# A change to a kernel

A Trainium2 kernel in Tile. Each change is traced through the code before it is run; then its result is given, and at the end why.

## The inputs

From the reference program:

~~~python
D_MODEL = 1024
BATCH = 1
SEQ = 256
DEPTH = 1
CHUNK = 64
N_META = 16
Q_BLOCK = 128
HEAD_DIM = 64
N_HEADS_FOX = 8
N_HEADS_SB = 8
WIDTH_FOX = N_HEADS_FOX * HEAD_DIM
WIDTH_SB = N_HEADS_SB * HEAD_DIM
D_FF = 2816
CONV_WIDTH = 3
EPS = 1e-6
SPLIT_SIZES = (WIDTH_FOX, WIDTH_FOX, WIDTH_FOX, N_HEADS_FOX,
               WIDTH_SB, WIDTH_SB, WIDTH_SB, D_MODEL, D_MODEL)
PROJ_WIDTH = sum(SPLIT_SIZES)
SPLIT_POINTS = tuple(sum(SPLIT_SIZES[:i + 1]) for i in range(len(SPLIT_SIZES) - 1))
PLE_DIM = 256
N_DIFF_HEADS = 8
DIFF_HEAD_DIM = 64
DIFF_V_DIM = 2 * DIFF_HEAD_DIM
N_RET_HEADS = 4
RET_KEY_DIM = 128
RET_VAL_DIM = 2 * RET_KEY_DIM
D_FF_2 = 4 * D_MODEL
RET_CHUNK = 128
DIFF_QK_W = N_DIFF_HEADS * 2 * DIFF_HEAD_DIM
DIFF_V_W = N_DIFF_HEADS * DIFF_V_DIM
RET_QK_W = N_RET_HEADS * RET_KEY_DIM
RET_V_W = N_RET_HEADS * RET_VAL_DIM
D_IN = sum(IN_SPLITS)
_drawn_inputs = setup_inputs
def setup_inputs(seed=0):
    out = dict(first_inputs(seed))
    for name, value in second_inputs(seed + 1).items():
        if name != "x":
            out[name + "_2"] = value
    return out
def setup_inputs(seed=0):
    import zlib
    import numpy as np
    out = dict(_drawn_inputs(seed))
    spreads = {}
    factors = {'conv_b': 3.039,
     'g_mix_2': 5.298,
     'lam_q1_2': 200.0,
     'lam_k1_2': 5.993,
     'lam_q2_2': 40.84,
     'lam_k2_2': 23.877,
     'g_diff_sub_2': 190.3,
     'g_ret_sub_2': 37.996,
     'g_mlp_2': 13.837,
     'g_ple_2': 200.0,
     'w_ple_gate_2': 31.568,
     'p_2': 8.0,
     'w_ple_2': 8.0}
    for name, (base, spread) in spreads.items():
        noise = np.random.default_rng([zlib.crc32(name.encode()), seed]).standard_normal(out[name].shape)
        drawn = base * np.exp(spread * noise) if base else spread * noise
        out[name] = __import__('jax').numpy.asarray(drawn.astype(out[name].dtype))
    for name, factor in factors.items():
        out[name] = (out[name] * factor).astype(out[name].dtype)
    return out
~~~

## The kernel

This version passes the check below. Parts that the changes do not touch are left out, as marked.

~~~python
from contextlib import ExitStack
import numpy as np
import concourse.bass as bass
import concourse.bass_isa as bass_isa
import concourse.tile as tile
from concourse import mybir
from concourse._compat import with_exitstack
F32 = mybir.dt.float32
F32R = mybir.dt.float32r
BF16 = mybir.dt.bfloat16
AF = mybir.ActivationFunctionType
ALU = mybir.AluOpType
AX = mybir.AxisListType
PSUM = bass.MemoryType.PSUM
P = 128
D = 1024
KD = D // P
L1 = 272
T0 = 14
NQ = L1 - T0
N2 = 256
FF1 = 2816
KF1 = FF1 // P
FF2 = 4096
KF2 = FF2 // P
EPS = 1e-6
NEG = -1.0e30
BIG = 2.0 ** 120
LAM_INIT = 0.2
SLAB = 8 * 264
SIGMOID = "sigmoid_and_others"
EXP_LN = "natural_log_exp_and_others"
AHEAD = 2
RAW = 5
WARM = 10
TOK1 = ((0, 128), (128, 128), (256, 16))
TOKQ = ((0, 86), (86, 86), (172, 86))
TOK2 = ((0, 128), (128, 128))
def f32(ap):
    return ap.bitcast(F32)
class Weights:
    def __init__(self, nc, raw, hi, lo, plan):
        self.nc, self.rawp, self.hip, self.lop = nc, raw, hi, lo
        self.plan = plan
        self.raw, self.parts = {}, {}
        self.loaded = 0
        self.units = 0
        self.todo = []
        self.at = 0
        self.share = self.lows = 0
    def load(self, upto):
        while self.loaded < min(upto, 2 * len(self.plan)):
            i, half = divmod(self.loaded, 2)
            src, nk, ncol = self.plan[i]
            k0, k1 = (nk // 2, nk) if half else (0, nk // 2)
            t = self.rawp.tile([P, SLAB // 2], F32, tag="raw", name="raw")
            v = t[:, :(k1 - k0) * ncol].rearrange("p (k c) -> p k c", k=k1 - k0)
            self.nc.sync.dma_start(v, src[k0 * P:k1 * P, :].rearrange("(k p) c -> p k c", p=P))
            self.raw[self.loaded] = t
            self.loaded += 1
    def split_unit(self):
        i, half = divmod(self.units, 2)
        if i >= len(self.plan):
            return
        _, nk, ncol = self.plan[i]
        if half == 0:
            self.parts[i] = (self.hip.tile([P, SLAB], F32R, tag="whi", name="whi"),
                             self.lop.tile([P, SLAB], F32R, tag="wlo", name="wlo"))
        hi, lo = self.parts[i]
        k0 = (nk // 2) * half
        k1 = nk if half else nk // 2
        a, b = k0 * ncol, k1 * ncol
        w = self.raw.pop(self.units)[:, :b - a]
        self.nc.scalar.activation(hi[:, a:b], w, AF.Copy)
        self.todo.append((lo[:, a:b], w, hi[:, a:b]))
        self.units += 1
    def finish(self, idle=False):
        for lo, w, hi in self.todo:
            self.lows += 1
            idle = idle or self.share and self.lows % self.share == 0
            eng = self.nc.gpsimd if idle else self.nc.vector
            eng.tensor_tensor(lo, w, f32(hi), ALU.subtract)
        self.todo = []
        self.load(self.units + RAW)
    def start(self, n=None):
        lead = self.units - 2 * self.at
        for _ in range(min(2 * AHEAD - lead, n or (2 if lead < 2 else 1))):
            self.split_unit()
    def pump(self, n=None):
        self.start(n)
        self.finish()
    def next(self):
        i = self.at
        while self.units < 2 * (i + 1):
            self.split_unit()
            self.finish()
        self.at = i + 1
        _, nk, ncol = self.plan[i]
        hi, lo = self.parts.pop(i)
        return (hi[:, :nk * ncol].rearrange("p (k c) -> p k c", k=nk),
                lo[:, :nk * ncol].rearrange("p (k c) -> p k c", k=nk))
class Side:
    def __init__(self):
        self.evacs, self.first = [], []
        self.active, self.queue = [], []
        self.clock = 0
        self.due = 0
    def add(self, gen, gap=2.0):
        self.queue.append((gen, gap))
    @staticmethod
    def step(gens):
        keep = []
        for g in gens:
            try:
                next(g)
                keep.append(g)
            except StopIteration:
                pass
        return keep
    def evac(self):
        self.first = self.step(self.first)
        keep = []
        for stage, g in sorted(self.evacs, key=lambda e: e[0]):
            if self.step([g]):
                keep.append((stage + 1, g))
        self.evacs = keep
    def tick(self):
        self.clock += 1
        self.active = self.step(self.active)
        if self.queue and self.clock >= self.due:
            g, gap = self.queue.pop(0)
            self.due = max(self.due + gap, self.clock + gap - 0.75)
            self.active += self.step([g])
    def flush(self):
        while self.evacs:
            self.evac()
    def drain(self):
        while self.queue or self.active:
            self.tick()
# ... lines 140 to 144 left out
):
    nc = tc.nc
    ctx.enter_context(tc.manual_schedule())
    cp = ctx.enter_context(tc.tile_pool(name="const", bufs=1))
    up = ctx.enter_context(tc.tile_pool(name="act", bufs=1))
    rawp = ctx.enter_context(tc.tile_pool(name="rawp", bufs=RAW))
    hip = ctx.enter_context(tc.tile_pool(name="hip", bufs=3))
    lop = ctx.enter_context(tc.tile_pool(name="lop", bufs=3))
    tp = ctx.enter_context(tc.tile_pool(name="tmp", bufs=2))
    sp = ctx.enter_context(tc.tile_pool(name="small", bufs=2))
    mmp = ctx.enter_context(tc.tile_pool(name="mm", bufs=4, space=PSUM))
    atp = ctx.enter_context(tc.tile_pool(name="at", bufs=4, space=PSUM))
    V, A, T, G = nc.vector, nc.scalar, nc.tensor, nc.gpsimd
    w_in, w_in_2 = w_in[0], w_in_2[0]
    plan = []
    def cols(w, c0, n, k0=0, nk=KD):
        plan.append((w[k0 * P:(k0 + nk) * P, c0:c0 + n], nk, n))
    def all_cols(w, c0, width, step=256, nk=KD):
        for c in range(c0, c0 + width, step):
            cols(w, c, step, 0, nk)
    cols(w_in, 1024, 256)
    cols(w_in, 1280, 264)
# ... lines 167 to 195 left out
    all_cols(w_ple_gate[0], 0, D)
    ws = Weights(nc, rawp, hip, lop, plan)
    side = Side()
    def unit(tag, dtype=F32, shape=(P, KD, N2)):
        return up.tile(list(shape), dtype, tag=tag, name=tag)
    tab = cp.tile([P, 256], F32, name="tab")
# ... lines 202 to 204 left out
    gc = cp.tile([P, 256], F32, name="gc")
# ... lines 206 to 209 left out
    A.dma_start(htok[0:16, 0, :], meta)
    nc.sync.dma_start(htok[16:128, 0, :half], x0[0:112, :half])
    A.dma_start(htok[:, 1, :half], x0[112:240, :half])
    nc.sync.dma_start(tab, table[:, 0:256])
    nc.sync.dma_start(grow[0:32, 0, :], norm_gains[0].rearrange("a (k p) -> (a k) p", p=P))
    A.dma_start(htok2[0:16, :], x0[240:256, :])
    ws.load(1)
    nc.sync.dma_start(htok[16:128, 0, half:], x0[0:112, half:])
    A.dma_start(htok[:, 1, half:], x0[112:240, half:])
    ws.load(RAW)
    A.preload_act_table_set(EXP_LN)
    for r0, ap in ((0, g_mix[0]), (8, g_diff[0]), (9, g_ret[0].rearrange("h (a p) -> (h a p)", p=P)),
                   (17, g_mlp[0]), (25, g_ple[0]), (33, g_final)):
# ... lines 223 to 230 left out
    dist = cp.tile([P, 384], F32, name="dist")
    G.dma_start(dist, table[:, 1092:1476])
    bf = cp.tile([8, 1], F32, name="bf")
    G.dma_start(bf, b_forget.rearrange("a h -> h a"))
    lamv = cp.tile([1, 4, 64], F32, name="lamv")
    for i, ap in enumerate((lam_q1, lam_q2, lam_k1, lam_k2)):
        G.dma_start(lamv[:, i, :], ap)
    ones = cp.tile([P, P], F32, name="ones")
    nones = cp.tile([P, P], F32, name="nones")
    trir = cp.tile([P, P], F32R, name="trir")
    ss0 = cp.tile([P, 3], F32, name="ss0")
    epsc = cp.tile([P, 1], F32, name="epsc")
    ccol = cp.tile([P, 3, 8], F32, name="ccol")
    identb = cp.tile([P, P], BF16, name="identb")
    maskb = cp.tile([P, 2, 418], BF16, name="maskb")
# ... lines 246 to 252 left out
    def bank(pool, tag):
        return pool.tile([P, 512], F32, tag=tag, name=tag)
    def at():
        return bank(atp, "at")
    def mm():
        return bank(mmp, "mm")
    def mul(o, a, b):
        V.tensor_tensor(o, a, b, ALU.mult)
    def add(o, a, b):
        V.tensor_tensor(o, a, b, ALU.add)
    def stt(o, a, s, b, op0=ALU.mult, op1=ALU.mult):
        V.scalar_tensor_tensor(out=o, in0=a, scalar=s, in1=b, op0=op0, op1=op1)
    def split(hi, lo, src):
        A.activation(hi, src, AF.Copy)
        V.tensor_tensor(lo, src, f32(hi), ALU.subtract)
    def split_gain(hi, lo, src, g):
        A.activation(hi, src, AF.Identity, scale=g)
        stt(lo, src, g, f32(hi), ALU.mult, ALU.subtract)
    def mm3(ps, sh, sl, mh, ml, first, last, part=None):
        if part != 1:
            T.matmul(ps, sh, mh, start=first, stop=False)
            T.matmul(ps, sl, mh, start=False, stop=False)
        if part != 0:
            T.matmul(ps, sh, ml, start=False, stop=last)
    def feat_tile(ps, W, c, m, X, k, kx, s0, n, first, last, part=None):
        mm3(ps[:m, :n], W[0][:, k, c:c + m], W[1][:, k, c:c + m],
            X[0](kx)[:, s0:s0 + n], X[1](kx)[:, s0:s0 + n], first, last, part)
    def chunks(hi, lo):
        return (lambda k: hi[:, k, :]), (lambda k: lo[:, k, :])
    def rstd_narrow(ss, rows, c, invn, cap=False):
        y0 = sp.tile([P, 16], F32, tag="ny", name="ny")[:rows, :c]
        t = sp.tile([P, 16], F32, tag="nt", name="nt")[:rows, :c]
        y = sp.tile([P, 16], F32, tag="nr", name="nr")[:rows, :c]
        hv = sp.tile([P, 16], F32, tag="nh", name="nh")[:rows, :c]
        if cap:
            v = sp.tile([P, 16], F32, tag="nv", name="nv")[:rows, :c]
            keep = sp.tile([P, 16], F32, tag="nk", name="nk")[:rows, :c]
            V.tensor_scalar(out=keep, in0=ss, scalar1=BIG, scalar2=None, op0=ALU.is_lt)
            V.tensor_scalar(out=v, in0=ss, scalar1=BIG, scalar2=invn, op0=ALU.min, op1=ALU.mult)
            V.tensor_scalar(out=v, in0=v, scalar1=EPS, scalar2=None, op0=ALU.add)
            low = sp.tile([P, 16], F32, tag="nl", name="nl")[:rows, :c]
            V.tensor_scalar(out=low, in0=v, scalar1=2.0 ** 60, scalar2=None, op0=ALU.is_le)
            stt(keep, low, 2.0 ** -32, keep, ALU.max, ALU.mult)
            stt(v, low, 2.0 ** -64, v, ALU.max, ALU.mult)
            A.activation(y0, v, AF.Ln)
            V.tensor_scalar(out=hv, in0=v, scalar1=-0.5, scalar2=None, op0=ALU.mult)
        else:
            A.activation(y0, ss, AF.Ln, bias=epsc[:rows, 0:1], scale=invn)
            V.tensor_scalar(out=hv, in0=ss, scalar1=-0.5 * invn, scalar2=-0.5 * EPS, op0=ALU.mult,
                            op1=ALU.add)
        A.activation(y0, y0, AF.Exp, scale=-0.5)
        if c <= 3:
            for i in range(c):
                stt(t[:, i:i + 1], y0[:, i:i + 1], y0[:, i:i + 1], hv[:, i:i + 1])
        else:
            mul(t, y0, y0)
            mul(t, t, hv)
        stt(y, t, 1.5, y0, ALU.add, ALU.mult)
        if cap:
            mul(y, y, keep)
        return y
    class Sums:
        def __init__(self, toks, count=KD, new=None, acc=False, early=False, mixed=False):
            self.toks, self.left, self.ps, self.new = toks, count, None, new or at
            self.acc, self.early, self.mixed, self.held = acc, early, mixed, None
        def tile(self, n):
            if self.acc and self.held is None:
                self.held = tp_tile("acc", n)
                return self.held
            return tp_tile("sq", n)
        def columns(self, sq):
            first = self.ps is None
            if first:
                self.ps = self.new()
            for i, (t0, n) in enumerate(self.toks):
                T.matmul(self.ps[:n, i:i + 1], sq[:, t0:t0 + n], ones[:, 0:1],
                         start=first and i == 0, stop=self.left == 0, skip_group_check=True)
        def add(self, sq):
            self.left -= 1
            if self.acc and self.left:
                if sq is not self.held:
                    eng = G if self.mixed and self.left % 2 else V
                    eng.tensor_tensor(self.held, self.held, sq, ALU.add)
                if self.left == 1 and self.early:
                    self.columns(self.held)
                return
            if self.acc and not self.early:
                self.columns(self.held)
            self.columns(sq)
        def rstd(self, invn=1.0 / D):
            rows = max(n for _, n in self.toks)
            n = len(self.toks)
            return rstd_narrow(self.ps[:rows, :n], rows, n, invn)
    def bcast(ps, y, toks):
        for i, (t0, n) in enumerate(toks):
            T.matmul(ps[:, t0:t0 + n], y[0:n, i:i + 1].to_broadcast([n, P]), ident[0:n, 0:n],
                     start=True, stop=True)
    def tp_tile(tag, n):
        if tag == "acc":
            return tp.tile([P, NQ], F32, tag="acc", name="acc", bufs=2)[:, :n]
        if n <= L1:
            return tp.tile([P, L1], F32, tag="s", name=tag, bufs=8)[:, :n]
        return tp.tile([P, 418], F32, tag="b", name=tag, bufs=7)[:, :n]
    def period(gen=None, finish=True):
        ws.start()
        side.evac()
        if gen is not None:
            side.evacs.append((0, gen))
        side.tick()
        if finish:
            ws.finish()
    def feat_tiles(slabs, X, s0, n):
        for _ in range(slabs):
            W = ws.next()
            for c in range(0, W[0].shape[2] - W[0].shape[2] % P, P):
                yield lambda ps, k, nk, part=None, W=W, c=c: feat_tile(
                    ps, W, c, P, X, k, k, s0, n, k == 0, k == nk - 1, part)
    def token_tiles(slabs, X):
        for _ in range(slabs):
            W = ws.next()
            for t in range(2):
                yield lambda ps, k, nk, part=None, W=W, ts=slice(t * P, (t + 1) * P): mm3(
                    ps[:, 0:256], X[0](k)[:, ts], X[1](k)[:, ts], W[0][:, k, :], W[1][:, k, :],
                    k == 0, k == nk - 1, part)
    def linear(tiles, nk, evac, wave=0, make=None, sums=None, after=None, settle=9, hold=0, pump=(2, 4)):
        j = 0
        if wave:
            for _ in range(settle):
                if side.evacs:
                    side.evac()
            got = [next(tiles) for _ in range(wave)]
            pss = [mm() for _ in got]
            sqs = []
            for k in range(nk):
                if make is not None:
                    sqs.append(make(k))
                for part in ((0, 1) if make is not None else (None,)):
                    for ps, f in zip(pss, got):
                        f(ps, k, nk, part)
                if sums is not None and k:
                    sums.add(sqs[k - 1])
                if make is None and k in pump:
                    ws.pump(1)
                if k == nk - 2:
                    side.flush()
            if sums is not None:
                sums.add(sqs[nk - 1])
            if after is not None:
                side.first = side.step([after])
            for ps in pss:
                side.evacs.append((0, evac(ps, j)))
                side.tick()
                j += 1
            if after is None:
                side.evac()
                ws.pump()
        for f in tiles:
            ps = mm()
            for k in range(nk):
                f(ps, k, nk)
                if k == 4 and side.first:
                    side.first = side.step(side.first)
            period(evac(ps, j), j + 1 != hold)
            j += 1
    def deep(groups, kall, X, n, evac, hold=False):
        side.flush()
        for g in range(groups):
            pss = [mm(), mm()]
            for k0 in range(0, kall, 8):
                W = ws.next()
                nk = min(8, kall - k0)
                for t in range(2):
                    for k in range(nk):
                        feat_tile(pss[t], W, t * P, P, X, k, k0 + k, 0, n,
                                  k0 + k == 0, k0 + k == kall - 1)
                    last = k0 + nk == kall
                    period(evac(pss[t], 2 * g + t) if last else None,
                           not hold or not last or 2 * g + t + 1 < 2 * groups)
    R = cp.tile([P, KD, NQ], F32, name="R")
    xh = unit("xh", F32R, (P, KD, L1))
    xl = unit("xl", F32R, (P, KD, L1))
    X1 = chunks(xh, xl)
    zb = cp.tile([P, 512], BF16, name="zb")
    V.memset(zb, 0.0)
    ps = mm()
    for _ in range(WARM):
# ... lines 439 to 445 left out
    T.transpose(gps[:, 0:32], grow[0:32, 0, :], ident[0:32, 0:32])
    A.activation(gc[:, 0:32], gps[:, 0:32], AF.Copy)
    def head_transpose(k):
        ps = at()
        ks = slice(k * P, (k + 1) * P)
        T.transpose(ps[:, 0:128], htok[:, 0, ks], ident)
        T.transpose(ps[:, 128:256], htok[:, 1, ks], ident)
        T.transpose(ps[:, 256:272], htok2[0:16, ks], ident[0:16, 0:16])
        return ps
    heads = {}
    junk = unit("u3", shape=(P, 2, D))
    def sumsq(o, src, acc):
        V.tensor_tensor_reduce(out=o, in0=src, in1=src, op0=ALU.mult, op1=ALU.add, scale=1.0,
                               scalar=0.0, accum_out=acc)
    sumsq(junk[0:16, 1], htok2[0:16, :], ss0[0:16, 2:3])
    def head_high(k):
        A.activation(xh[:, k, :], heads[k][:, 0:L1], AF.Identity, scale=gc[:, k:k + 1])
    def head_make(k):
        if k == 0:
# ... lines 465 to 469 left out
        if k + 1 < KD:
            head_high(k + 1)
        stt(xl[:, k, :], heads[k][:, 0:L1], gc[:, k:k + 1], f32(xh[:, k, :]), ALU.mult, ALU.subtract)
        A.activation(R[:, k, :], heads.pop(k)[:, T0:L1], AF.Copy)
        if k in (0, 4, 6):
            ws.split_unit()
        if k == 7:
            sumsq(junk[:, 1], htok[:, 1, :], ss0[:, 1:2])
            A.activation(junk[:, 0], htok[:, 0, :], AF.Square, accum_out=ss0[:, 0:1])
        if k in (1, 5, 7):
            ws.finish()
    rb = up.tile([P, L1], F32, tag="rbA", name="rb")
    rb8 = up.tile([P, NQ], F32, tag="rbB", name="rb8")
    def first_stats():
        y = rstd_narrow(ss0, P, 3, 1.0 / D)
        yield
        ps = at()
        bcast(ps, y, TOK1)
        A.activation(rb, ps[:, :L1], AF.Copy)
        A.activation(rb8, ps[:, T0:L1], AF.Copy, scale=0.125)
    def set_up():
        A.activation(maskb.rearrange("p a c -> p (a c)"), mask32, AF.Copy)
        A.activation(identb, ident, AF.Copy)
        A.activation(trir, ntri, AF.Copy)
        ps = at()
        T.transpose(ps[:, 32:73], grow[0:41, 1, :], ident[0:41, 0:41])
        T.transpose(ps[:, 73:161], grow[0:88, 2, :], ident[0:88, 0:88])
        T.transpose(ps[:, 161:249], grow[0:88, 3, :], ident[0:88, 0:88])
        A.activation(gc[:, 32:249], ps[:, 32:249], AF.Copy)
        V.tensor_scalar(out=gc[:, 40:41], in0=gc[:, 40:41], scalar1=1.0 - LAM_INIT, scalar2=None,
                        op0=ALU.mult)
        yield
    nlam = cp.tile([P, 1], F32, name="nlam")
    def lam_task():
        t = sp.tile([1, 2, 64], F32, tag="lt", name="lt")
        s = sp.tile([1, 4], F32, tag="ls", name="ls")
        mul(t, lamv[:, 0:2, :], lamv[:, 2:4, :])
        V.tensor_reduce(out=s[:, 0:2], in_=t, axis=AX.X, op=ALU.add)
        A.activation(s[:, 0:2], s[:, 0:2], AF.Exp)
        V.tensor_tensor(s[:, 2:3], s[:, 1:2], s[:, 0:1], ALU.subtract)
        V.tensor_scalar(out=s[:, 3:4], in0=s[:, 2:3], scalar1=-LAM_INIT, scalar2=None, op0=ALU.add)
        yield
        ps = at()
        T.matmul(ps[:, 0:1], ones[0:1, :], s[0:1, 3:4], start=True, stop=True)
        V.tensor_copy(nlam, ps[:, 0:1])
    G_MIX, G_DIFF, G_RET, G_MLP, G_PLE, G_FIN = 32, 40, 41, 49, 57, 65
    CW, CB = (73, 117, 161), 205
    def g1(i):
        return gc[:, i:i + 1]
# ... lines 519 to 524 left out
    def ev_v(ps, c, fox):
        vf = tp_tile("vf", L1)
        mul(vf, ps[:, :L1], rb)
        yield
        pt = at()
# ... lines 530 to 534 left out
        if fox:
            A.activation(vext[:, :, 2 * c, 0:64], v[:, :, 0:64], AF.Copy)
            A.activation(vext[:, :, 2 * c + 1, 64:128], v[:, :, 64:128], AF.Copy)
            A.activation(vext2[:, 2 * c, 0:64], pt[0:16, 256:320], AF.Copy)
# ... lines 539 to 546 left out
        V.tensor_scalar(out=nx, in0=nx, scalar1=-1.0, scalar2=bf, op0=ALU.mult, op1=ALU.subtract)
        A.activation(t, nx, AF.Abs)
        A.activation(t, t, AF.Exp, scale=-1.0)
        A.activation(t, t, AF.Ln, bias=1.0)
        yield
        stt(nx, nx, 0.0, t, ALU.max, ALU.add)
        V.tensor_tensor_scan(out=t, data0=nx, data1=nx, initial=0.0, op0=ALU.add, op1=ALU.bypass)
# ... lines 554 to 560 left out
    def ev_k(k):
        def go(ps, c):
            mul(k[:, c, :], ps[:, :L1], rb)
            yield
        return go
    def ev_q(q, task, gap):
        def go(ps, c):
            mul(q[:, c, :], ps[:, :NQ], rb8)
            side.add(task(2 * c), gap)
            side.add(task(2 * c + 1), gap)
            yield
        return go
    def scores(S, m, k, q, c, r):
        T.matmul(S[:, 0:418], identb, maskb[:, m, :], start=True, stop=False, skip_group_check=True)
        k, q = k[r:r + 64, c, :], q[r:r + 64, c, :]
        T.matmul(S[:, 0:258], k[:, 0:128], q, start=False, stop=False, skip_group_check=True)
        T.matmul(S[:, 258:402], k[:, 128:256], q[:, 114:258], start=False, stop=False,
                 skip_group_check=True)
        T.matmul(S[0:16, 402:418], k[:, 256:272], q[:, 242:258], start=False, stop=True,
                 skip_group_check=True)
    pair = {}
    def fox(h):
        c, r = h // 2, 64 * (h % 2)
        S = at()
# ... lines 585 to 587 left out
        V.tensor_scalar(out=m, in0=S[:, 0:258], scalar1=ccol[:, 0, h:h + 1], scalar2=None, op0=ALU.add)
# ... lines 589 to 600 left out
        ps = at()
# ... lines 602 to 619 left out
    def sbk(h):
        c, r = h // 2, 64 * (h % 2)
        S = at()
# ... lines 623 to 626 left out
        A.activation(a, a, AF.Exp, scale=-1.0)
        A.activation(a, a, AF.Ln, bias=1.0)
        stt(a, S[:, 0:418], 0.0, a, ALU.max, ALU.add)
        ah, al = [tp.tile([P, 418], F32R, tag="b", name="sp", bufs=7) for _ in range(2)]
# ... lines 631 to 642 left out
        ps = pair["s"]
# ... lines 644 to 653 left out
    def va_phase():
        W = None
        for i in range(2):
            units = ws.units
            W = W2 = None
            if i == 0:
# ... lines 660 to 662 left out
                for k in range(KD):
                    head_make(k)
                    if k == 0:
                        W = ws.next()
# ... lines 667 to 675 left out
            else:
                W = ws.next()
# ... lines 678 to 682 left out
        ps = mm()
# ... lines 684 to 686 left out
    def at_offset(evac, j0):
        return lambda ps, j: evac(ps, j + j0)
# ... lines 689 to 699 left out
    def ev_gate(ps, j):
        mul((ga if j < 8 else gb)[:, j % 8, :], ps[:, :NQ], rbq)
        yield
# ... lines 703 to 705 left out
    def sigmoids():
        A.preload_act_table_set(SIGMOID)
        for g in (ga, gb):
            for k in range(0, KD, 2):
                A.activation(g[:, k:k + 2, :], g[:, k:k + 2, :], AF.Sigmoid)
                yield
        A.preload_act_table_set(EXP_LN)
    side.active += side.step([sigmoids()])
    def ev_fox(ps, j):
        mul(ga[:, j, :], ps[:, :NQ], ga[:, j, :])
        yield
# ... lines 717 to 719 left out
    def ev_mix(ps, j):
        t = tp_tile("t", NQ)
        mul(t, ps[:, :NQ], gb[:, j, :])
        add(t, t, ga[:, j, :])
        A.activation(xh[:, j, 0:NQ], t, AF.Copy)
        yield
        (G if j < 6 else V).tensor_tensor(xl[:, j, 0:NQ], t, f32(xh[:, j, 0:NQ]), ALU.subtract)
    OB = (lambda k: Oh[:, 4 + k, :]), (lambda k: Ol[:, 4 + k, :])
# ... lines 728 to 737 left out
    def ev_raw(n, sums):
        def go(ps, j):
            sq = sums.tile(n)
            A.activation(sq, ps[:, :n], AF.Square)
            A.activation(raw[:, j, 0:n], ps[:, :n], AF.Copy)
            yield
            sums.add(sq)
        return go
    def p_prep():
        for k in range(2):
            ps = at()
            for t in range(2):
                T.transpose(ps[:, t * P:(t + 1) * P], ptok[:, t, k * P:(k + 1) * P], ident)
            yield
            split(ph[:, k, :], pl[:, k, :], ps[:, 0:N2])
        yield
        for k in range(2):
            split(pwh[:, k, :], pwl[:, k, :], pwr[:, k, 0:768])
            yield
        split(pw[:, 4:6, :], pw[:, 6:8, :], pwr[:, :, 768:1024])
    side.add(p_prep())
    sm = Sums(TOKQ, acc=True, early=True)
    linear(feat_tiles(4, X1, 0, NQ), KD, ev_raw(NQ, sm), wave=3, hold=KD)
    side.drain()
    ple = unit("ple", shape=(P, 2, D))
    def residual(sums, after, toks, off, n, gout, gnext, fill):
# ... lines 764 to 775 left out
        def res(k):
            return R[:, k, off:off + n]
        def normed(k, eng):
            t = tp_tile("t", n)
            stt(t, raw[:, k, 0:n], g1(gout + k), pb[:, :n])
            eng.tensor_tensor(res(k), res(k), t, ALU.add)
        def high(k):
            A.activation(hi[:, k, 0:n], res(k), AF.Identity, scale=g1(gnext + k))
            sqs[k] = after.tile(n)
            A.activation(sqs[k], res(k), AF.Square)
# ... lines 786 to 803 left out
    def next_rstd(sums, n, dst, box, table=None):
        y = box["y"] = sums.rstd()
        if table is not None:
            A.preload_act_table_set(table)
        yield
        ps = at()
        bcast(ps, y, sums.toks)
        for d, s in dst:
            A.activation(d, ps[:, :n], AF.Copy, scale=s)
# ... lines 813 to 838 left out
    rb2 = up.tile([P, NQ], F32, tag="rbC", name="rb2")
    conv = {}
    def ev_conv(ps, j):
# ... lines 842 to 847 left out
        t = tp.tile([P, 418], F32, tag="b", name="cv", bufs=7)[:, :N2]
# ... lines 849 to 861 left out
    ws.share = 4
    linear(feat_tiles(KF1, X2, 0, NQ), KD, ev_conv, wave=3, make=make, sums=s1,
           after=next_rstd(s1, NQ, [(rb2, 1.0)], box))
    ws.share = 0
    raw = unit("u7", shape=(P, KD, NQ))
    sf = Sums(TOK2, acc=True, early=True)
    deep(4, KF1, (lambda k: fh[k // 8][:, k % 8, :], lambda k: fl[k // 8][:, k % 8, :]), N2,
         ev_raw(N2, sf), hold=True)
    A.preload_act_table_set(EXP_LN)
    sx = Sums(TOK2, acc=True, mixed=True)
    X3, make = residual(sf, sx, TOK2, 2, N2, 24, G_MIX, ple_filler(
        (pw[:, 4:6, :], pw[:, 6:8, :]), 768, ([], [((0, 1), 768, 256)], [])))
    Rx = R[:, :, 2:258]
    rb3 = up.tile([P, N2], F32, tag="rbA", name="rb3")
    rbn = up.tile([P, N2], F32, tag="rbB", name="rbn")
    rbk = up.tile([P, N2], F32, tag="rbC", name="rbk")
    q2 = unit("u0")
    k2 = unit("u1")
    va = unit("u2", shape=(P, 2, D))
    u3 = unit("u3")
    qr, kr = u3[:, 0:4, :], u3[:, 4:8, :]
    vr = unit("u4", shape=(P, 2, D))
    yr = unit("u7", shape=(P, 2, D))
    ya = None
    def ev_to(dst, scale, j0=0, task=None):
        def go(ps, j):
            mul(dst[:, j0 + j, :], ps[:, :N2], scale)
            if task is not None:
                side.add(task(j0 + j), 3.0)
            yield
        return go
    def ev_tokens(dst):
        def go(ps, j):
            c, t = divmod(j, 2)
            A.activation(dst[:, t, c * 256:(c + 1) * 256], ps[:, 0:256], AF.Identity,
                         scale=r3[:, t:t + 1])
            yield
        return go
    ssd = cp.tile([P, 16], F32, name="ssd")
    ssr = cp.tile([P, 8], F32, name="ssr")
    def diff(h):
        al = tp_tile("al", 384)
        A.activation(al, dist, AF.Copy, scale=float(2.0 ** -(h + 1)))
        S = [at(), at()]
        for a, b in ((0, 128), (128, 384)):
            for c in range(2):
                q, k = q2[64 * c:64 * c + 64, h, :], k2[64 * c:64 * c + 64, h, :]
                T.matmul(S[c][:, a:b], q[:, a:a + 128], k[:, 0:b - a], start=True, stop=True)
        yield
        nl = [tp_tile("nl", 384), tp_tile("nl", 384)]
        st = sp.tile([P, 8], F32, tag="st", name="st")
        for c in range(2):
            for t, (a, b) in enumerate(((0, 128), (128, 384))):
                i = 2 * c + t
                V.tensor_tensor_reduce(out=nl[c][:, a:b], in0=S[c][:, a:b], in1=al[:, a:b],
                                       op0=ALU.add, op1=ALU.min, scale=1.0, scalar=3.0e38,
                                       accum_out=st[:, i:i + 1])
                A.activation(nl[c][:, a:b], nl[c][:, a:b], AF.Exp, bias=st[:, i:i + 1], scale=-1.0,
                             accum_out=st[:, 4 + i:5 + i])
        yield
        rs = sp.tile([P, 4], F32, tag="rs", name="rs")
        V.reciprocal(rs, st[:, 4:8])
        V.tensor_scalar(out=rs[:, 2:4], in0=rs[:, 2:4], scalar1=nlam, scalar2=None, op0=ALU.mult)
        for t, (a, b) in enumerate(((0, 128), (128, 384))):
            V.tensor_scalar(out=nl[1][:, a:b], in0=nl[1][:, a:b], scalar1=rs[:, 2 + t:3 + t],
                            scalar2=None, op0=ALU.mult)
            stt(nl[0][:, a:b], nl[0][:, a:b], rs[:, t:t + 1], nl[1][:, a:b], ALU.mult, ALU.add)
        pt = at()
        for i in range(3):
            T.transpose(pt[:, i * P:(i + 1) * P], nl[0][:, i * P:(i + 1) * P], ident)
        yield
        aT = tp_tile("aT", 384)
        A.activation(aT, pt[:, 0:384], AF.Copy)
        ps = at()
        hs = slice(h * P, (h + 1) * P)
        T.matmul(ps[:, 0:128], aT[:, 0:128], va[:, 0, hs], start=True, stop=True)
        T.matmul(ps[:, 128:256], aT[:, 128:256], va[:, 0, hs], start=True, stop=False)
        T.matmul(ps[:, 128:256], aT[:, 256:384], va[:, 1, hs], start=False, stop=True)
        yield
        A.activation(ya[:, :, hs], ps[:, 0:256].rearrange("p (t c) -> p t c", t=2), AF.Copy)
        sq = tp_tile("sq", N2)
        V.tensor_scalar(out=sq, in0=ps[:, 0:256], scalar1=-2.0 ** 64, scalar2=2.0 ** 64, op0=ALU.max,
                        op1=ALU.min)
        yield
        for t in range(2):
            cs = slice(t * P, (t + 1) * P)
            A.activation(sq[:, cs], sq[:, cs], AF.Square, scale=2.0 ** -4,
                         accum_out=ssd[:, 2 * h + t:2 * h + t + 1])
    def scaled(y, r):
        for t in range(2):
            V.tensor_scalar(out=y[:, t, :], in0=y[:, t, :], scalar1=r[:, t:t + 1], scalar2=None,
                            op0=ALU.mult)
    def diff_norm():
        y = rstd_narrow(ssd, P, 16, 2.0, cap=True)
        yield
        ps = {}
# ... lines 958 to 968 left out
    def ret_norm():
        for _ in range(3):
            yield
        y = rstd_narrow(ssr, P, 8, 1.0 / 256)
        yield
        for k in range(KD):
            t = tp_tile("t", N2)
            A.activation(t, gr[:, k, :], AF.Sigmoid)
            mul(gr[:, k, :], gr[:, k, :], t)
            if k % 2:
                yield
        A.activation(gate_a, gate_a, AF.Sigmoid)
        ps = {}
        for i in range(6):
            if i < 4:
                scaled(yr[:, :, i * 256:(i + 1) * 256], y[:, 2 * i:2 * i + 2])
            if 0 < i < 5:
                ps[i] = at()
                for j in range(4):
                    e, t = divmod(j, 2)
                    c = (2 * i - 2 + e) * P
                    T.transpose(ps[i][:, j * P:(j + 1) * P], yr[:, t, c:c + P], ident)
            if i > 1:
                src = ps.pop(i - 1)
                for e in range(2):
                    k = 2 * i - 4 + e
                    t = tp_tile("t", N2)
                    stt(t, src[:, e * N2:(e + 1) * N2], g1(G_RET + k), gr[:, k, :])
                    split(yrh[:, k, :], yrl[:, k, :], t)
            yield
    def ret(h):
        dec = tp_tile("dec", 384)
        G.dma_start(dec, table[:, 1476 + 384 * h:1860 + 384 * h])
        S = at()
        T.matmul(S[:, 0:256], kr[:, h, 0:128], qr[:, h, :], start=True, stop=True)
        T.matmul(S[:, 256:384], kr[:, h, 128:256], qr[:, h, 128:256], start=True, stop=True)
        yield
        s = tp_tile("e", 418)[:, :384]
        mul(s, S[:, 0:384], dec)
        yield
        ps = at()
        vs = slice(h * 256, (h + 1) * 256)
        T.matmul(ps[:, 0:256], s[:, 0:128], vr[:, 0, vs], start=True, stop=True)
        T.matmul(ps[:, 256:512], s[:, 128:256], vr[:, 0, vs], start=True, stop=False)
        T.matmul(ps[:, 256:512], s[:, 256:384], vr[:, 1, vs], start=False, stop=True)
        yield
        A.activation(yr[:, :, vs], ps.rearrange("p (t c) -> p t c", t=2), AF.Copy)
        for t in range(2):
            A.activation(tp_tile("sq", N2), ps[:, t * N2:(t + 1) * N2], AF.Square,
                         accum_out=ssr[:, 2 * h + t:2 * h + t + 1])
        yield
    def ev_qk(ps, j):
        return ev_to(q2 if j < 2 else k2, rbn if j < 2 else rb3)(ps, j % 2)
    linear(feat_tiles(2, X3, 0, N2), KD, ev_qk, wave=3, make=make, sums=sx,
           after=next_rstd(sx, N2, [(rbn, -0.125), (rb3, 1.0), (rbk, 128.0 ** -0.5)], box))
    r3 = cp.tile([P, 2], F32, name="r3")
    V.tensor_copy(r3, box["y"])
    linear(token_tiles(4, X3), KD, ev_tokens(va))
    side.flush()
    ya = unit("u5", shape=(P, 2, D))
    side.add(diff(0), 3.0)
    side.add(diff(1), 3.0)
    for j in (2, 4, 6):
        linear(feat_tiles(1, X3, 0, N2), KD, ev_to(q2, rbn, j))
        linear(feat_tiles(1, X3, 0, N2), KD, ev_to(k2, rb3, j, diff))
    linear(feat_tiles(2, X3, 0, N2), KD, ev_to(qr, rb3))
    linear(feat_tiles(2, X3, 0, N2), KD, ev_to(kr, rbk))
    linear(token_tiles(4, X3), KD, ev_tokens(vr))
    side.flush()
    for h in range(4):
        side.add(ret(h))
    gr = unit("u6")
    linear(feat_tiles(4, X3, 0, N2), KD, ev_to(gr, rb3))
    yah = unit("u0", F32R)
    yal = unit("u1", F32R)
    gate_a = unit("u2")
    side.add(diff_norm(), 1.0)
    yrh = unit("u3", F32R)
    linear(feat_tiles(4, X3, 0, N2), KD, ev_to(gate_a, rb3))
    side.flush()
    side.drain()
    yrl = unit("u5", F32R)
    side.add(ret_norm(), 1.0)
    gate_r = unit("u4")
    linear(feat_tiles(4, X3, 0, N2), KD, ev_to(gate_r, rb3))
    side.flush()
    def ev_brd(ps, j):
        mul(gate_a[:, j, :], ps[:, :N2], gate_a[:, j, :])
        yield
    linear(feat_tiles(4, chunks(yah, yal), 0, N2), KD, ev_brd)
    side.drain()
    A.activation(gate_r, gate_r, AF.Sigmoid)
    A.preload_act_table_set(EXP_LN)
    mh = unit("xh", F32R, (P, KD, L1))
    ml = unit("xl", F32R, (P, KD, L1))
    def ev_brr(ps, j):
        t = tp_tile("t", NQ)[:, :N2]
        mul(t, ps[:, :N2], gate_r[:, j, :])
        add(t, t, gate_a[:, j, :])
        A.activation(mh[:, j, 0:N2], t, AF.Copy)
        yield
        V.tensor_tensor(ml[:, j, 0:N2], t, f32(mh[:, j, 0:N2]), ALU.subtract)
    linear(feat_tiles(4, chunks(yrh, yrl), 0, N2), KD, ev_brr)
    side.flush()
    xh = unit("u3", F32R)
    xl = unit("u5", F32R)
    def ev_x(hi, lo, scale, gain, sums, turn=None):
        def go(ps, j):
            r = Rx[:, j, :]
            if scale is None:
                add(r, ps[:, :N2], r)
            else:
                t = tp_tile("t", N2)
                mul(t, ps[:, :N2], scale)
                add(r, r, t)
            A.activation(hi[:, j, :], r, AF.Identity, scale=g1(gain + j))
            sq = sums.tile(N2)
            A.activation(sq, r, AF.Square)
            yield
            stt(lo[:, j, :], r, g1(gain + j), f32(hi[:, j, :]), ALU.mult, ALU.subtract)
            if turn is not None:
                turn(j, r)
            sums.add(sq)
        return go
    s2 = Sums(TOK2, acc=True)
    linear(feat_tiles(4, chunks(mh, ml), 0, N2), KD, ev_x(xh, xl, None, G_MLP, s2), wave=3)
    gh = [unit(f"u{i}", F32R) for i in (0, 1, 2, 4)]
    gl = [unit(f"u{i}", F32R) for i in (6, 7)]
    rbs = up.tile([P, N2], F32, tag="rbA", name="rbs")
    def ev_ff1(ps, j):
        t = tp_tile("t", NQ)[:, :N2]
        A.activation(t, ps[:, :N2], AF.Relu)
        hi, lo = gh[j // 8][:, j % 8, :], gl[j // 8][:, j % 8, :]
        mul(t, t, t)
        A.activation(hi, t, AF.Copy)
        yield
        V.tensor_tensor(lo, t, f32(hi), ALU.subtract)
    side.evac()
    gl += [unit(t, F32R, (P, KD, L1))[:, :, 0:N2] for t in ("xh", "xl")]
    linear(feat_tiles(16, chunks(xh, xl), 0, N2), KD, ev_ff1, wave=3, settle=0)
    side.flush()
    def square_rb():
        yield from next_rstd(s2, N2, [(rbs, 1.0)], box)
        mul(rbs, rbs, rbs)
    side.add(square_rb())
    xh2 = unit("u3", F32R)
    xl2 = unit("u5", F32R)
    ob = []
    def turn(j, r):
        if j == 0:
            ob.extend([at() for _ in range(4)])
        for t in range(2):
            T.transpose(ob[2 * t + j // 4][:, (j % 4) * P:(j % 4 + 1) * P], r[:, t * P:(t + 1) * P],
                        ident)
    s3 = Sums(TOK2, KD, mm, True)
    deep(4, KF2, (lambda k: gh[k // 8][:, k % 8, :], lambda k: gl[k // 8][:, k % 8, :]), N2,
         ev_x(xh2, xl2, rbs, G_PLE, s3, turn))
    side.evac()
    gfin = unit("u0", shape=(P, D))
    G.dma_start(gfin, g_final[None, :].to_broadcast([P, D]))
    yo = unit("u1", shape=(P, 2, D))
    ssp = cp.tile([P, 8], F32, name="ssp")
    def gate_rstd():
        box["y"] = s3.rstd()
        A.preload_act_table_set(SIGMOID)
        yield
    def ev_ple_gate(ps, j):
        c, t = divmod(j, 2)
        cs = slice(c * 256, (c + 1) * 256)
        g = tp_tile("t", N2)
        A.activation(g, ps[:, :N2], AF.Sigmoid, scale=box["y"][:, t:t + 1])
        if j == 7:
            A.preload_act_table_set(EXP_LN)
        yield
        mul(g, g, ple[:, t, cs])
        add(g, ob[2 * t + c // 2][:, (c % 2) * 256:(c % 2 + 1) * 256], g)
        yield
        sq = tp_tile("sq", N2)
        if j == 7:
            sumsq(sq, g, ssp[:, 4 * t + c:4 * t + c + 1])
        else:
            A.activation(sq, g, AF.Square, accum_out=ssp[:, 4 * t + c:4 * t + c + 1])
        mul(yo[:, t, cs], g, gfin[:, cs])
    linear(token_tiles(4, chunks(xh2, xl2)), KD, ev_ple_gate, wave=3, settle=0, after=gate_rstd())
    for _, gen in side.evacs:
        for _ in gen:
            pass
    ss = sp.tile([P, 2], F32, tag="sf", name="sf")
    V.tensor_reduce(out=ss, in_=ssp.rearrange("p (t c) -> p t c", t=2), axis=AX.X, op=ALU.add)
    y = rstd_narrow(ss, P, 2, 1.0 / D)
    for i in range(4):
        t, cs = i // 2, slice((i % 2) * 512, (i % 2 + 1) * 512)
        if i == 1:
            A.activation(yo[:, t, cs], yo[:, t, cs], AF.Copy, scale=y[:, t:t + 1])
        else:
            V.tensor_scalar(out=yo[:, t, cs], in0=yo[:, t, cs], scalar1=y[:, t:t + 1], scalar2=None,
                            op0=ALU.mult)
        nc.sync.dma_start(out[0, t * P:(t + 1) * P, cs], yo[:, t, cs])
def _table():
    p = np.arange(P, dtype=np.float64)[:, None]
    t = np.zeros((P, 3012), np.float64)
    t[:, 0:128] = np.eye(P)
    t[:, 128:256] = -(p >= np.arange(P)[None, :]).astype(np.float64)
    q = np.concatenate([np.arange(T0, L1), np.arange(128, L1), np.arange(256, L1)])[None, :]
    s = p + np.concatenate([np.zeros(258), np.full(144, 128.0), np.full(16, 256.0)])[None, :]
    t[:, 256:674] = np.where((s <= q) & (s < L1), 0.0, NEG)
    t[:, 674:1092] = np.where((s < q) & (s < L1), 0.0, NEG)
    d = np.concatenate([p - np.arange(128)[None, :], p + 128 - np.arange(256)[None, :]], axis=1)
    t[:, 1092:1476] = np.where(d >= 0, d, -NEG)
    for h in range(4):
        lg = np.log(1.0 - 2.0 ** (-5.0 - h))
        r = np.concatenate([np.arange(256)[None, :] - p, np.arange(128)[None, :] - p], axis=1)
        t[:, 1476 + 384 * h:1860 + 384 * h] = np.where(r >= 0, np.exp(lg * np.maximum(r, 0)), 0.0)
    return t.astype(np.float32)
_INS = ['x', 'meta_tokens', 'norm_gains', 'w_in', 'b_forget', 'w_o_fox', 'w_o_sb', 'w_out', 'w_up',
        'conv_w', 'conv_b', 'w_down', 'p_2', 'g_mix_2', 'w_in_2', 'lam_q1_2', 'lam_k1_2', 'lam_q2_2',
        'lam_k2_2', 'g_diff_sub_2', 'g_ret_sub_2', 'w_branch_diff_2', 'w_branch_ret_2', 'w_out_2',
        'g_mlp_2', 'w_ff1_2', 'w_ff2_2', 'g_ple_2', 'w_ple_gate_2', 'w_ple_2', 'g_final_2', 'table']
_OUTS = [((1, 256, 1024), 'float32')]
def kernel(**inputs):
    import concourse.bacc as _bacc
    import concourse.tile as _tile
    from concourse import mybir as _mybir
    from concourse.bass_utils import run_bass_kernel_spmd as _run
    inputs = dict(inputs, table=_table())
    nc = _bacc.Bacc("TRN2", target_bir_lowering=False, num_devices=1)
    arrays, args = {}, []
    for name in _INS:
        a = np.ascontiguousarray(inputs[name])
        arrays[f"in_{name}_dram"] = a
        args.append(nc.dram_tensor(f"in_{name}_dram", a.shape, _mybir.dt.from_np(a.dtype), kind="ExternalInput").ap())
    for i, (shape, dtype) in enumerate(_OUTS):
        dt = _mybir.dt.from_np(np.dtype(dtype))
        args.append(nc.dram_tensor(f"out_{i}_dram", shape, dt, kind="ExternalOutput").ap())
# ... lines 1203 to 1207 left out
~~~

## The check

Each version is built for the chip and then run in the instruction-level simulator with its race detector on. The run must end, and the outputs must be finite and agree with the reference within bounds. A version can fail by a data race, a semaphore race, a deadlock, NaN or inf, wrong values, a read of memory that it has not written, or a refusal by the build. The simulator fills memory that was never written with NaN and refuses most reads of bytes that still belong to an earlier tile. Tile gives a tile its slot at its first write; tiles of one tag take their slots in the order in which the code first writes them, while other ready work may be reordered; a deadlock over slots is found when the kernel is built.

## Change 1, to the kernel above

~~~diff
--- before.py
+++ after.py
@@ -36,6 +36,8 @@
 TOK1 = ((0, 128), (128, 128), (256, 16))
 TOKQ = ((0, 86), (86, 86), (172, 86))
 TOK2 = ((0, 128), (128, 128))
+BY_COLS = [(c, t) for c in range(4) for t in range(2)]
+GATES = BY_COLS[:4] + [(2, 0), (3, 0), (2, 1), (3, 1)]
 def f32(ap):
     return ap.bitcast(F32)
 class Weights:
@@ -367,13 +369,14 @@
             for c in range(0, W[0].shape[2] - W[0].shape[2] % P, P):
                 yield lambda ps, k, nk, part=None, W=W, c=c: feat_tile(
                     ps, W, c, P, X, k, k, s0, n, k == 0, k == nk - 1, part)
-    def token_tiles(slabs, X):
-        for _ in range(slabs):
-            W = ws.next()
-            for t in range(2):
-                yield lambda ps, k, nk, part=None, W=W, ts=slice(t * P, (t + 1) * P): mm3(
-                    ps[:, 0:256], X[0](k)[:, ts], X[1](k)[:, ts], W[0][:, k, :], W[1][:, k, :],
-                    k == 0, k == nk - 1, part)
+    def token_tiles(order, X):
+        W = {}
+        for c, t in order:
+            if c not in W:
+                W[c] = ws.next()
+            yield lambda ps, k, nk, part=None, W=W[c], ts=slice(t * P, (t + 1) * P): mm3(
+                ps[:, 0:256], X[0](k)[:, ts], X[1](k)[:, ts], W[0][:, k, :], W[1][:, k, :],
+                k == 0, k == nk - 1, part)
     def linear(tiles, nk, evac, wave=0, make=None, sums=None, after=None, settle=9, hold=0, pump=(2, 4)):
         j = 0
         if wave:
@@ -1023,7 +1026,7 @@
            after=next_rstd(sx, N2, [(rbn, -0.125), (rb3, 1.0), (rbk, 128.0 ** -0.5)], box))
     r3 = cp.tile([P, 2], F32, name="r3")
     V.tensor_copy(r3, box["y"])
-    linear(token_tiles(4, X3), KD, ev_tokens(va))
+    linear(token_tiles(BY_COLS, X3), KD, ev_tokens(va))
     side.flush()
     ya = unit("u5", shape=(P, 2, D))
     side.add(diff(0), 3.0)
@@ -1033,7 +1036,7 @@
         linear(feat_tiles(1, X3, 0, N2), KD, ev_to(k2, rb3, j, diff))
     linear(feat_tiles(2, X3, 0, N2), KD, ev_to(qr, rb3))
     linear(feat_tiles(2, X3, 0, N2), KD, ev_to(kr, rbk))
-    linear(token_tiles(4, X3), KD, ev_tokens(vr))
+    linear(token_tiles(BY_COLS, X3), KD, ev_tokens(vr))
     side.flush()
     for h in range(4):
         side.add(ret(h))
@@ -1133,37 +1136,41 @@
         A.preload_act_table_set(SIGMOID)
         yield
     def ev_ple_gate(ps, j):
-        c, t = divmod(j, 2)
+        c, t = GATES[j]
         cs = slice(c * 256, (c + 1) * 256)
         g = tp_tile("t", N2)
         A.activation(g, ps[:, :N2], AF.Sigmoid, scale=box["y"][:, t:t + 1])
-        if j == 7:
+        if c == 3:
             A.preload_act_table_set(EXP_LN)
-        yield
+        if c < 2:
+            yield
         mul(g, g, ple[:, t, cs])
         add(g, ob[2 * t + c // 2][:, (c % 2) * 256:(c % 2 + 1) * 256], g)
-        yield
         sq = tp_tile("sq", N2)
-        if j == 7:
-            sumsq(sq, g, ssp[:, 4 * t + c:4 * t + c + 1])
-        else:
-            A.activation(sq, g, AF.Square, accum_out=ssp[:, 4 * t + c:4 * t + c + 1])
+        acc = ssp[:, 4 * t + c:4 * t + c + 1]
+        if c < 3:
+            if c < 2:
+                yield
+            A.activation(sq, g, AF.Square, accum_out=acc)
+            mul(yo[:, t, cs], g, gfin[:, cs])
+            return
+        sumsq(sq, g, acc)
         mul(yo[:, t, cs], g, gfin[:, cs])
-    linear(token_tiles(4, chunks(xh2, xl2)), KD, ev_ple_gate, wave=3, settle=0, after=gate_rstd())
-    for _, gen in side.evacs:
+        ss = sp.tile([P, 1], F32, tag="sf", name="sf")
+        V.tensor_reduce(out=ss, in_=ssp[:, 4 * t:4 * t + 4], axis=AX.X, op=ALU.add)
+        y = rstd_narrow(ss, P, 1, 1.0 / D)
+        if t == 0:
+            A.preload_act_table_set(SIGMOID)
+        V.tensor_scalar(out=yo[:, t, 0:512], in0=yo[:, t, 0:512], scalar1=y, scalar2=None,
+                        op0=ALU.mult)
+        nc.sync.dma_start(out[0, t * P:(t + 1) * P, 0:512], yo[:, t, 0:512])
+        A.activation(yo[:, t, 512:1024], yo[:, t, 512:1024], AF.Copy, scale=y)
+        nc.sync.dma_start(out[0, t * P:(t + 1) * P, 512:1024], yo[:, t, 512:1024])
+        yield
+    linear(token_tiles(GATES, chunks(xh2, xl2)), KD, ev_ple_gate, wave=3, settle=0, after=gate_rstd())
+    for _, gen in sorted(side.evacs, key=lambda e: -e[0]):
         for _ in gen:
             pass
-    ss = sp.tile([P, 2], F32, tag="sf", name="sf")
-    V.tensor_reduce(out=ss, in_=ssp.rearrange("p (t c) -> p t c", t=2), axis=AX.X, op=ALU.add)
-    y = rstd_narrow(ss, P, 2, 1.0 / D)
-    for i in range(4):
-        t, cs = i // 2, slice((i % 2) * 512, (i % 2 + 1) * 512)
-        if i == 1:
-            A.activation(yo[:, t, cs], yo[:, t, cs], AF.Copy, scale=y[:, t:t + 1])
-        else:
-            V.tensor_scalar(out=yo[:, t, cs], in0=yo[:, t, cs], scalar1=y[:, t:t + 1], scalar2=None,
-                            op0=ALU.mult)
-        nc.sync.dma_start(out[0, t * P:(t + 1) * P, cs], yo[:, t, cs])
 def _table():
     p = np.arange(P, dtype=np.float64)[:, None]
     t = np.zeros((P, 3012), np.float64)
~~~

### Trace

1. The hunks, in order.
 - Constants: `BY_COLS` is (0,0),(0,1),(1,0),(1,1),(2,0),(2,1),(3,0),(3,1). `GATES` keeps the first four, then (2,0),(3,0),(2,1),(3,1).
 - `token_tiles` takes an order and keeps its slabs in a dict. It touches the `whi`/`wlo` tiles (bufs 3) and the `ws.next()` timing.
 - The `va` and `vr` calls pass `BY_COLS`.
 - `ev_ple_gate` gets its (c,t) from `GATES`, with fewer yields for c>=2. The c==3 tiles now do the final norm and the store for their own t. Touched: tag `s`, `ssp`, `yo`, `gfin`, `ob`, `sf`, the `ny/nt/nr/nh` tags, and the ACT table sets.
 - The tail loop is sorted, and the old final reduce/rstd/store block is removed.

2. `va` and `vr`. With `BY_COLS`, `if c not in W: W[c] = ws.next()` fires at (0,0),(1,0),(2,0),(3,0), which are the same four moments as `for _ in range(slabs)`. The default `W=W[c]` is evaluated when the lambda is made, so each lambda holds its own pair. `ts` is as before. The emitted matmuls are identical.

3. Slabs under `GATES`. `all_cols(w_ple_gate[0], 0, D)` is the last entry of the plan, so slabs 0..3 here are its end. `ws.next()` is called at j=0, 2, 4 and 5, the last one tile earlier than before. Is slab 2 still alive for j=6, after slab 3 was taken? There are three `whi` slots: slab 3 takes the slot freed by slab 0 or an older slab, and no slab 4 exists (`if i >= len(self.plan): return`). Slab 2's slot is never claimed again.

4. Is slab 3 ready by j=5? Count units from this call's slab 0. The wave takes slabs 0 and 1 (at=2). If units stood at 4, `pump(1)` at k=2 and k=4 makes units 4 and 5, which are slab 2. The period after j=3 has lead 2, so `start` makes unit 6. At j=4 `next` sets at=3; that period has lead 1 and makes unit 7. `finish` follows each time because `j + 1 != hold` with hold=0 is true. Had a unit been missing, `while self.units < 2 * (i + 1)` would make it. The write of slab 3's hi waits at most for slab 0's matmuls (j=0 and 1), which the code issues in the wave before it. No cycle forms.

5. Trips of the evacuations. j=0,1,2 are appended at stage 0 after the wave; `gate_rstd` runs its first step before them, so `box["y"]` exists.
 - Period j=3: j0,j1,j2 do Sigmoid and yield. j3 is appended.
 - Period j=4: j3 does Sigmoid; j0,j1,j2 do mul, add, the `sq` call, then yield. j4 is appended.
 - Period j=5: j4 (c=2) runs from Sigmoid to `return` in one step. j3 does mul and add. j0,j1,j2 do Square and `mul(yo...)` and end. j5 is appended.
 - Period j=6: j5 (c=3, t=0) runs to its last yield; then j3 does Square and `mul(yo...)` and ends. j6 is appended.
 - Period j=7: j6 (c=2, t=1) runs whole; j5 ends. j7 is appended.
 - Tail: `side.evacs` holds only j7, which runs to its end.

6. Does j5 reduce `ssp[:, 0:4]` before all four columns exist? Column 0 is (0,0)=j0, column 1 is (1,0)=j2, column 2 is (2,0)=j4, column 3 is j5's own `sumsq`. j0, j2 and j4 wrote in period j=5, and j5 reduces in period j=6. For j7, columns 4..7 come from j1 (period 5), j3 (period 6), j6 (period 7) and j7 itself. All eight writers are issued before their reader, and Tile adds the waits from the tile's access history.

7. Is `yo[:, t, :]` complete before it is scaled? For t=0: columns 0:256 by j0, 256:512 by j2, 512:768 by j4, 768:1024 by j5's `mul`, which stands before the reduce. For t=1: j1, j3, j6, j7. Each half is scaled once, 0:512 on Vector and 512:1024 on ScalarE, and each is stored by its own DMA after its scaling. The four stores cover 2 x 128 rows x 1024 columns, as the removed loop did. The removed block carried no other work.

8. `nr` has bufs 2 and `box["y"]` is one of its tiles. j5's `rstd_narrow` takes a second slot, and j7's a third tile. Could j7's write overwrite `box["y"]`, or wait for ever? The last read of `box["y"]` is j7's own Sigmoid, issued before its rstd. The other tile's last reads are j5's scalings. Whichever slot is given, its release depends only on earlier instructions. `sf` has two [P,1] tiles in two slots. `ny`, `nt` and `nh` are dead after each call.

9. Tag `s`, 8 slots. `sq` is now obtained before the second yield for c<2 but written after it; g4 and sq4 are first written in between. A slot is taken at first write, so the order is g0,g1,g2,g3,g4,sq4,sq0,sq1,sq2. If every one stayed live, sq2 would be the ninth. But g4 and sq4 are released by j4's Square and `mul`, issued earlier, and g0 by j0's `mul(yo...)`, issued before sq1. Nothing waits on a later instruction.

10. ACT tables. j5: Sigmoid, preload EXP_LN, Ln and Exp in the rstd, preload SIGMOID (t==0), a Copy, then j3's Square, then j6's and j7's Sigmoid. j7 then preloads EXP_LN before its Ln/Exp. Does Copy or Square run under a set without it? The Trainium skill's ScalarE page says cheap functions such as copy appear in every set as filler, and that a load is normally placed before any activation needing one; the code before the change already ran Square after the SIGMOID preload. Each Ln, Exp and Sigmoid follows its own preload.

11. PSUM. Each `mm` bank is read by one Sigmoid in the next period, as before: j=7's bank needs at most j3's Sigmoid, issued in period j=4. The `at` banks are the four `ob` tiles; c=2 reads `ob[2*t+1][:, 0:256]` and c=3 reads 256:512, matching `turn`'s `j // 4`. The new code calls no `at()`. Vector's `add` has one PSUM input (`ob`) and one SBUF input (`g`).

12. Operands. `rstd_narrow(ss, P, 1, 1.0 / D)` has c=1, so the `c <= 3` loop runs once over [P,1] slices. `V.tensor_reduce` reads [P,4] into [P,1]. `scalar1=y` and `scale=y` are [P,1] pointer scalars in fp32. The Trainium skill's VectorE and ScalarE pages both allow such per-partition operands. The early `return` in the generator is StopIteration, which `Side.step` catches.

13. `gfin` and `ple`: the `gfin` DMA is issued before `linear`, and the first `mul(yo..., gfin)` is in period j=5. `ple` is read under the same indices t, cs as before, only in another order. Its producer is partly left out, but it precedes this call in the code.

14. Weighing. No fault was found in slots, order, coverage or operands. The riskiest new access is j5's early reduce of `ssp[:, 0:4]`, with the scaling of `yo[:, 0, :]`, while other evacuations are unfinished. It is closed by j4 having no yield for c=2 and by j0 and j2 ending in period j=5. The forecast is that the version passes.

Verdict before the run: it passes the check (chance of passing: 91 in 100).

### Result

The version passed the check.

## Why change 1 passed

A near version read memory that it had not written, or went out of bounds:

~~~text
RuntimeError: Attempt to read data for sbuf tensor ssp_10811 (id: 1068) accessed memory that's partially uninitialized
~~~

From that version to this one:

~~~diff
--- before.py
+++ after.py
@@ -1143,5 +1143,5 @@
         if c == 3:
             A.preload_act_table_set(EXP_LN)
-        else:
+        if c < 2:
             yield
         mul(g, g, ple[:, t, cs])
@@ -1150,5 +1150,6 @@
         acc = ssp[:, 4 * t + c:4 * t + c + 1]
         if c < 3:
-            yield
+            if c < 2:
+                yield
             A.activation(sq, g, AF.Square, accum_out=acc)
             mul(yo[:, t, cs], g, gfin[:, cs])
~~~

The easiest place to break is the early reduce in the (3,0) tile, j=5. `V.tensor_reduce(out=ss, in_=ssp[:, 4 * t:4 * t + 4]` needs columns 0 to 3, and column 2 comes from j=4, (2,0). `side.evac` steps generators by `sorted(self.evacs, key=lambda e: e[0])`, youngest stage first, so in the period of j=6 the stage-0 j5 runs before any older generator.

Both `if c < 2:` guards let j4 run through its Square in the period of j=5, one period ahead of that reduce. j0 and j2 end in that same period.

In the near version `else: yield` and the bare `yield` applied to c=2. j4 then did its Sigmoid in period 5, would do mul and add in period 6 and Square in period 7. j5 reduces first in period 6, so column 2 of `ssp` had no writer yet. That fits the message "partially uninitialized" on `ssp`; the column itself is inferred, likely. Even one yield would fail, because j5 steps before a stage-1 j4 (not run). For t=1 the near version's j6 would still be open at the tail, where `key=lambda e: -e[0]` finishes it before j7; in the version that passed, j6 already ends in the period of j=7 and the tail holds only j7.

The order of emission comes from the code, and Tile builds dependencies from the accesses already made: a reader emitted before its writer gets no dependency on it. The message agrees with that.

The trace in hindsight. The forecast was right. Steps 5 and 6 decided it: the hand-run periods put j4's Square in period 5 and j5's reduce in period 6, and step 14 named that read as the riskiest. Recounted: nine tiles of tag `s` in step 9's order, four `ob` banks, units 4 to 7 over the wave and the periods of j=3 and j=4, all agree with the code. Step 4 rested on a starting count ("If units stood at 4" in substance), covered by the `while` loop in `next`; step 13 rested on left-out lines for `ple`. The successful build settles the slot doubts of steps 3, 8 and 9, and the run the coverage of step 7 in the simulator; the run settles nothing about the chip.

To carry over. When a final reduction moves into one of several staged generators, list for each column read the period of its write and the order in which one evac pass steps the stages; a younger generator that steps first must find every writer finished in an earlier pass.
